# MoE section: earlier first hidden turn, the first small-expert gather split over two stream steps, and the last job's output scattered in plain float32

A Trainium2 kernel in raw Bass, reviewed for correctness before it was run.

## The reference

~~~python
import jax, jax.numpy as jnp
from jax import lax
import numpy as np
D_MODEL = 1024
BATCH = 1
SEQ = 256
DEPTH = 2
N_A_LAYERS = DEPTH // 2
RET_HEADS = D_MODEL // 256
RET_DK = 256
RET_DV = 512
RET_CHUNK = 128
ATT_HEADS = D_MODEL // 128
ATT_HD = 128
MOBA_BLOCK = 256
MOBA_TOPK = 3
MOBA_QCHUNK = 16
D_FF = 2816
N_EXPERTS = 8
MOE_TOP_K = 2
D_FF_EXPERT = 3584
ALPHA = (2 * DEPTH) ** 0.25
BETA = (8 * DEPTH) ** -0.25
LN_EPS = 1e-5
GN_EPS = 1e-6
NEG_INF = -1e30
kernel_name = 'hybrid_retnet_moba_yoco_moe'
def layer_norm(x, g, b):
    xf = x.astype(jnp.float32)
    mu = jnp.mean(xf, -1, keepdims=True)
    var = jnp.mean(jnp.square(xf - mu), -1, keepdims=True)
    return ((xf - mu) * lax.rsqrt(var + LN_EPS) * g + b).astype(x.dtype)
def swiglu(x, w_in, w_out):
    gate, up = jnp.split(x @ w_in, 2, axis=-1)
    return (jax.nn.silu(gate) * up) @ w_out
def moe_swiglu(x, router, w_in, w_out):
    B, T, D = x.shape
    xt = x.reshape(B * T, D)
    logits = (xt @ router).astype(jnp.float32)
    top_v, top_i = lax.top_k(logits, MOE_TOP_K)
    top_w = jax.nn.softmax(top_v, axis=-1)
    gates = jnp.sum(jax.nn.one_hot(top_i, N_EXPERTS, dtype=jnp.float32) * top_w[..., None], axis=1)
    out = jnp.zeros_like(xt)
    for e in range(N_EXPERTS):
        out = out + gates[:, e:e + 1].astype(x.dtype) * swiglu(xt, w_in[e], w_out[e])
    return out.reshape(B, T, D)
def retention(x, w_in, gn_g, gn_b, w_out):
    B, T, _ = x.shape
    H, DK, DV, C = RET_HEADS, RET_DK, RET_DV, RET_CHUNK
    n = T // C
    q, k, v, g = jnp.split(x @ w_in, [H * DK, 2 * H * DK, 2 * H * DK + H * DV], axis=-1)
    def to_chunks(t, d):
        return t.astype(jnp.float32).reshape(B, n, C, H, d).transpose(1, 0, 3, 2, 4)
    qc = to_chunks(q, DK)
    kc = to_chunks(k * DK ** -0.5, DK)
    vc = to_chunks(v, DV)
    lg = jnp.log1p(-jnp.exp2(-5.0 - jnp.arange(H, dtype=jnp.float32)))
    i = jnp.arange(C)
    rel = i[:, None] - i[None, :]
    inner_decay = jnp.where(rel >= 0, jnp.exp(jnp.maximum(rel, 0) * lg[:, None, None]), 0.0)
    q_decay = jnp.exp((i + 1) * lg[:, None])[..., None]
    k_decay = jnp.exp((C - 1 - i) * lg[:, None])[..., None]
    chunk_decay = jnp.exp(C * lg)[:, None, None]
    def step(state, inp):
        qi, ki, vi = inp
        att = jnp.einsum('bhid,bhjd->bhij', qi, ki) * inner_decay
        y = (jnp.einsum('bhij,bhjv->bhiv', att, vi)
             + jnp.einsum('bhid,bhdv->bhiv', qi * q_decay, state))
        state = state * chunk_decay + jnp.einsum('bhjd,bhjv->bhdv', ki * k_decay, vi)
        return state, y
    s0 = jnp.zeros((B, H, DK, DV), jnp.float32)
    _, ys = lax.scan(step, s0, (qc, kc, vc))
    y = ys.transpose(1, 0, 3, 2, 4).reshape(B, T, H, DV)
    mu = jnp.mean(y, -1, keepdims=True)
    var = jnp.mean(jnp.square(y - mu), -1, keepdims=True)
    yn = ((y - mu) * lax.rsqrt(var + GN_EPS)).reshape(B, T, H * DV) * gn_g + gn_b
    return (jax.nn.silu(g) * yn.astype(x.dtype)) @ w_out
def shared_kv(h, kv_w):
    B, T, _ = h.shape
    k, v = jnp.split(h @ kv_w, 2, axis=-1)
    nb = -(-T // MOBA_BLOCK)
    pad = nb * MOBA_BLOCK - T
    def to_heads(t):
        t = t.reshape(B, T, ATT_HEADS, ATT_HD).transpose(0, 2, 1, 3)
        return jnp.pad(t, ((0, 0), (0, 0), (0, pad), (0, 0)))
    kp, vp = to_heads(k), to_heads(v)
    k_mean = kp.reshape(B, ATT_HEADS, nb, MOBA_BLOCK, ATT_HD).mean(axis=3)
    return kp, vp, k_mean
def moba_attention(x, w_q, w_out, kp, vp, k_mean):
    B, T, _ = x.shape
    H, HD, BL = ATT_HEADS, ATT_HD, MOBA_BLOCK
    nb = k_mean.shape[2]
    ks = min(MOBA_TOPK, nb)
    scale = HD ** -0.5
    slopes = jnp.exp2(-8.0 / H * (jnp.arange(H, dtype=jnp.float32) + 1.0))
    q = (x @ w_q).reshape(B, T, H, HD).transpose(0, 2, 1, 3)
    gate = jnp.einsum('bhtd,bhnd->bhtn', q, k_mean).astype(jnp.float32)
    qblk = jnp.arange(T) // BL
    past = jnp.arange(nb)[None, :] < qblk[:, None]
    _, sel = lax.top_k(jnp.where(past, gate, NEG_INF), ks)
    kb = kp.reshape(B, H, nb, BL, HD)
    vb = vp.reshape(B, H, nb, BL, HD)
    gather = jax.vmap(jax.vmap(lambda blocks, ix: blocks[ix]))
    offs = jnp.arange(BL)
    def attend(c):
        t0 = c * MOBA_QCHUNK
        blk = t0 // BL
        tq = t0 + jnp.arange(MOBA_QCHUNK)
        qc = lax.dynamic_slice_in_dim(q, t0, MOBA_QCHUNK, axis=2)
        ic = lax.dynamic_slice_in_dim(sel, t0, MOBA_QCHUNK, axis=2)
        kg, vg = gather(kb, ic), gather(vb, ic)
        sg = jnp.einsum('bhqd,bhqnkd->bhqnk', qc, kg).astype(jnp.float32) * scale
        kpos = ic[..., None] * BL + offs
        dist_g = (tq[None, None, :, None, None] - kpos).astype(jnp.float32)
        sg = sg - slopes[None, :, None, None, None] * dist_g
        sg = jnp.where((ic < blk)[..., None], sg, NEG_INF)
        ko = lax.dynamic_slice_in_dim(kp, blk * BL, BL, axis=2)
        vo = lax.dynamic_slice_in_dim(vp, blk * BL, BL, axis=2)
        so = jnp.einsum('bhqd,bhkd->bhqk', qc, ko).astype(jnp.float32) * scale
        opos = blk * BL + offs
        dist_o = (tq[:, None] - opos[None, :]).astype(jnp.float32)
        so = so - slopes[None, :, None, None] * dist_o[None, None]
        so = jnp.where((opos[None, :] <= tq[:, None])[None, None], so, NEG_INF)
        s_all = jnp.concatenate([sg.reshape(B, H, MOBA_QCHUNK, ks * BL), so], axis=-1)
        p = jax.nn.softmax(s_all, axis=-1).astype(vp.dtype)
        pg = p[..., :ks * BL].reshape(B, H, MOBA_QCHUNK, ks, BL)
        po = p[..., ks * BL:]
        return (jnp.einsum('bhqnk,bhqnkd->bhqd', pg, vg)
                + jnp.einsum('bhqk,bhkd->bhqd', po, vo))
    outs = lax.map(attend, jnp.arange(T // MOBA_QCHUNK))
    o = outs.transpose(1, 0, 3, 2, 4).reshape(B, T, H * HD)
    return o @ w_out
def setup_inputs(seed: int = 0) -> dict:
    key = jax.random.key(seed)
    ks = jax.random.split(key, 16)
    D = D_MODEL
    n_a = N_A_LAYERS
    n_b = DEPTH - n_a
    n_dense = (DEPTH + 1) // 2
    n_moe = DEPTH // 2
    qk_w = RET_HEADS * RET_DK
    v_w = RET_HEADS * RET_DV
    def nrm(k, shape, scale):
        return jax.random.normal(k, shape, jnp.float32) * scale
    x = nrm(ks[0], (BATCH, SEQ, D), 1.0)
    ln_g = 1.0 + nrm(ks[1], (DEPTH, 2, D), 0.02)
    ln_b = nrm(ks[2], (DEPTH, 2, D), 0.02)
    col_scale = jnp.concatenate([jnp.ones((2 * qk_w,), jnp.float32),
                                 jnp.full((v_w,), BETA, jnp.float32),
                                 jnp.ones((v_w,), jnp.float32)])
    ret_w_in = nrm(ks[3], (n_a, D, 2 * qk_w + 2 * v_w), D ** -0.5) * col_scale
    ret_gn_g = 1.0 + nrm(ks[4], (n_a, v_w), 0.02)
    ret_gn_b = nrm(ks[5], (n_a, v_w), 0.02)
    ret_w_out = nrm(ks[6], (n_a, v_w, D), BETA * v_w ** -0.5)
    kv_scale = jnp.concatenate([jnp.ones((D,), jnp.float32), jnp.full((D,), BETA, jnp.float32)])
    kv_w = nrm(ks[7], (D, 2 * ATT_HEADS * ATT_HD), D ** -0.5) * kv_scale
    moba_w_q = nrm(ks[8], (n_b, D, ATT_HEADS * ATT_HD), D ** -0.5)
    moba_w_out = nrm(ks[9], (n_b, ATT_HEADS * ATT_HD, D), BETA * D ** -0.5)
    ffn_w_in = nrm(ks[10], (n_dense, D, 2 * D_FF), D ** -0.5)
    ffn_w_out = nrm(ks[11], (n_dense, D_FF, D), BETA * D_FF ** -0.5)
    moe_router = nrm(ks[12], (n_moe, D, N_EXPERTS), D ** -0.5)
    moe_w_in = nrm(ks[13], (n_moe, N_EXPERTS, D, 2 * D_FF_EXPERT), D ** -0.5)
    moe_w_out = nrm(ks[14], (n_moe, N_EXPERTS, D_FF_EXPERT, D), BETA * D_FF_EXPERT ** -0.5)
    return {'x': x, 'ln_g': ln_g, 'ln_b': ln_b,
            'ret_w_in': ret_w_in, 'ret_gn_g': ret_gn_g, 'ret_gn_b': ret_gn_b, 'ret_w_out': ret_w_out,
            'kv_w': kv_w, 'moba_w_q': moba_w_q, 'moba_w_out': moba_w_out,
            'ffn_w_in': ffn_w_in, 'ffn_w_out': ffn_w_out,
            'moe_router': moe_router, 'moe_w_in': moe_w_in, 'moe_w_out': moe_w_out}
def reference(x, ln_g, ln_b, ret_w_in, ret_gn_g, ret_gn_b, ret_w_out, kv_w, moba_w_q, moba_w_out,
              ffn_w_in, ffn_w_out, moe_router, moe_w_in, moe_w_out):
    h = x
    kp = vp = k_mean = None
    for layer in range(DEPTH):
        if layer < N_A_LAYERS:
            mix = retention(h, ret_w_in[layer], ret_gn_g[layer], ret_gn_b[layer], ret_w_out[layer])
        else:
            j = layer - N_A_LAYERS
            mix = moba_attention(h, moba_w_q[j], moba_w_out[j], kp, vp, k_mean)
        h = layer_norm(ALPHA * h + mix, ln_g[layer, 0], ln_b[layer, 0])
        if layer % 2 == 0:
            f = swiglu(h, ffn_w_in[layer // 2], ffn_w_out[layer // 2])
        else:
            f = moe_swiglu(h, moe_router[layer // 2], moe_w_in[layer // 2], moe_w_out[layer // 2])
        h = layer_norm(ALPHA * h + f, ln_g[layer, 1], ln_b[layer, 1])
        if layer == N_A_LAYERS - 1:
            kp, vp, k_mean = shared_kv(h, kv_w)
    return h
_drawn_inputs = setup_inputs
def setup_inputs(seed=0):
    import zlib
    import numpy as np
    out = dict(_drawn_inputs(seed))
    spreads = {}
    factors = {'ret_gn_g': 7.605, 'ret_gn_b': 8.0}
    for name, (base, spread) in spreads.items():
        noise = np.random.default_rng([zlib.crc32(name.encode()), seed]).standard_normal(out[name].shape)
        drawn = base * np.exp(spread * noise) if base else spread * noise
        out[name] = __import__('jax').numpy.asarray(drawn.astype(out[name].dtype))
    for name, factor in factors.items():
        out[name] = (out[name] * factor).astype(out[name].dtype)
    return out
~~~

## The kernel before

This version passed the check below.

Parts that the change does not touch are left out, as marked.

~~~python
import math
from contextlib import ExitStack
import concourse.bass as bass
import concourse.mybir as mybir
ALU = mybir.AluOpType
ACT = mybir.ActivationFunctionType
AX = mybir.AxisListType
F32 = mybir.dt.float32
F32R = mybir.dt.float32r
U32 = mybir.dt.uint32
I32 = mybir.dt.int32
P = 128
BANK = 512
RAW = 6
SPLIT = 3
AHEAD = 3
UNIT = 2048
PIECES = 4
WARM = (10, 12)
ROUTER_WARM = (12, 3, 5, 3)
ALIGN = 512
LN_EPS, GN_EPS = 1e-5, 1e-6
NEVER = 3e38
def build(nc, x, ln_g, ln_b, ret_w_in, ret_gn_g, ret_gn_b, ret_w_out, kv_w, moba_w_q, moba_w_out,
          ffn_w_in, ffn_w_out, moe_router, moe_w_in, moe_w_out, out):
    _, SEQ, D = x.shape
    T = SEQ // P
    KD = D // P
    DEPTH = ln_g.shape[0]
    ALPHA = (2 * DEPTH) ** 0.25
    RH = D // 256
    VW = ret_w_out.shape[1]
    DV = VW // RH
    RIN = ret_w_in.shape[2]
    AH = D // P
    FF = ffn_w_out.shape[1]
    FB = 256
    NFB = FF // FB
    EX = moe_router.shape[2]
    EFF = moe_w_out.shape[2]
    NEB = EFF // BANK
    assert T == 2 and KD == 8 and DV == BANK and NFB % 2 == 1 and EX == 8
    U_RET_IN = 0
    U_RET_OUT = U_RET_IN + RIN // BANK * 2
    U_FFN = U_RET_OUT + VW // P // 2
    U_KVQ = U_FFN + 3 * NFB
    U_ATT_OUT = U_KVQ + 3 * D // BANK * 2
    U_MOE = U_ATT_OUT + KD // 2
    MRAW = 8
    MSPLIT = 4
    JOB_UNITS = 42
    JOBS = EX
    W = 2 * BANK
    BLOCK_UNITS = [4, 4, 4, 2]
    BIG_STREAM = [(part, b, q) for part, b in (("gate", 0), ("up", 0), ("gate", 1), ("out", 0), ("up", 1), ("gate", 2),
# ... lines 56 to 58 left out
    HALF = P // 2
    POSITION = [0, 4, 1, 5, 2, 6, 3, 7]
    FIRST_SMALL = 4
    SMALL = [position >= FIRST_SMALL for position in POSITION]
    BIGS, SMALLS = SMALL.count(False), SMALL.count(True)
    FIRST_KEY = 1 << 14
    assert not SMALL[0] and SMALL[-1]
    BIG_SILU = {3: (0, 0), 4: (0, 1), 11: (1, 0), 12: (1, 1), 23: (2, 0), 24: (2, 1), 33: (3, 0)}
    BIG_MUL = {7: (0, 0), 8: (0, 1), 19: (1, 0), 20: (1, 1), 31: (2, 0), 32: (2, 1), 35: (3, 0)}
    BIG_TURN = {8: (0, 0), 10: (0, 1), 20: (1, 0), 22: (1, 1), 32: (2, 0), 34: (2, 1), 37: (3, 0)}
    BIG_LO = {9: (0, 0), 11: (0, 1), 21: (1, 0), 23: (1, 1), 33: (2, 0), 35: (2, 1), 38: (3, 0)}
    def units_of(j, part, b):
        return [(j, part, b, q) for q in range(BLOCK_UNITS[b])]
    LAST = len(BLOCK_UNITS) - 1
    STREAM, START = [], {}
# ... lines 74 to 88 left out
            if end:
                STREAM += small_out[mid:] + units_of(small, "out", b)
    END = {(j, part, b): n for n, (j, part, b, q) in enumerate(STREAM)}
    assert len(STREAM) == len(set(STREAM)) == JOBS * JOB_UNITS
    BIG_BLOCKS = [(j, b) for j in range(0, JOBS, 2) for b in range(LAST + 1)]
    SMALL_BLOCKS = [(j + 1, b) for j, b in BIG_BLOCKS]
    BIG_HALVES = [(j, b, half) for j, b in BIG_BLOCKS for half in range(BLOCK_UNITS[b] // 2)]
    SILU_AT = {END[j, "gate", b] + half: (j, b, half) for j, b, half in BIG_HALVES}
    MUL_AT = {END[j, "up", b] + half: (j, b, half) for j, b, half in BIG_HALVES}
    TURN_AT = {END[j, "up", b] + 2 + half: (j, b, half) for j, b, half in BIG_HALVES}
    LO_AT = {END[j, "up", b] + 3 + half: (j, b, half) for j, b, half in BIG_HALVES}
    GATE_AT = {END[j, "gate", b]: (j, b) for j, b in SMALL_BLOCKS}
    GATE_TURN_AT = {END[j, "gate", b] + 1: (j, b) for j, b in SMALL_BLOCKS}
    GATE_SUM_AT = {END[j, "gate", b] + (1 if b == LAST else 2): (j, b) for j, b in SMALL_BLOCKS}
    SMALL_SILU_AT = {END[j, "gate", b] + (2 if b == LAST else 3): (j, b) for j, b in SMALL_BLOCKS}
    UP_AT = {END[j, "up", b]: (j, b) for j, b in SMALL_BLOCKS}
    UP_TURN_AT = {END[j, "up", b] + 1: (j, b) for j, b in SMALL_BLOCKS}
    SMALL_MUL_AT = {END[j, "up", b] + 1: (j, b) for j, b in SMALL_BLOCKS}
    SMALL_HI_AT = {END[j, "up", b] + 1: (j, b) for j, b in SMALL_BLOCKS}
    SMALL_LO_AT = {END[j, "up", b] + 2: (j, b) for j, b in SMALL_BLOCKS}
    GATHER_AT = {START[j, b] + i: (pair, k) for pair in range(1, JOBS // 2)
                 for k, (j, b, i) in enumerate([(2 * pair - 2, 1, 6), (2 * pair - 2, 1, 8), (2 * pair - 2, 1, 9),
                                                (2 * pair - 2, 2, 6), (2 * pair - 2, 2, 8), (2 * pair - 2, 2, 9),
                                                (2 * pair - 2, 3, 3), (2 * pair - 2, 3, 5)])}
    SEL_AT = {START[j - j % 2, 2] + 1 + 2 * (j % 2): j for j in range(JOBS)}
    Y_AT = {END[j, "out", LAST] + j % 2: j for j in range(JOBS - 1)}
    SCATTER_AT = {END[j, "out", LAST] + (4 + 4 * t if SMALL[j] else 3 + 3 * t): (j, t) for j in range(JOBS - 2) for t in range(T)}
    SCATTER_AT.update({END[JOBS - 2, "out", LAST] + 3 + t: (JOBS - 2, t) for t in range(T)})
    ADD_AT = {n + 1: jt for n, jt in SCATTER_AT.items()}
    FIRST_GATHER = 5
    assert len(GATHER_AT) == KD * (JOBS // 2 - 1) and max(ADD_AT) == len(STREAM) and max(SMALL_LO_AT) < len(STREAM)
    QK_DRAINED = 4 + RH
    DR_XT = [0, QK_DRAINED + RH, QK_DRAINED + RH + 4, QK_DRAINED + RH + 14]
    FILLED_XT = [0, 4, 8, 12]
    ret_in = ret_w_in.rearrange("a (k p) n -> p (a k) n", p=P)
    ret_out = ret_w_out.rearrange("a (k p) n -> p (a k) n", p=P)
    kv_in = kv_w.rearrange("(k p) n -> p k n", p=P)
    q_in = moba_w_q.rearrange("a (k p) n -> p (a k) n", p=P)
    att_out = moba_w_out.rearrange("a (k p) n -> p (a k) n", p=P)
# ... lines 128 to 134 left out
    KVQ_DRAINED = DR_XT[2] + 4
    LAST_SUM = [U_FFN - 1, U_KVQ - 1, U_MOE - 1]
    IN_SLOTS = 24
    QK_UNITS = 8
    ctx = ExitStack()
    with ctx:
        def sem(name):
            return ctx.enter_context(nc.semaphore(name))
# ... lines 143 to 216 left out
        wlo_more, _ = place("wlo_more", [P, UNIT], F32R)
        xg_small = [place(f"xg_small{i}", [P, KD, P], F32R)[0] for i in range(2)]
        act4, act4_at = place("act4", [P, W])
        rows4, _ = place("rows4", [P, W], at=act4_at)
        act_small, _ = place("act_small", [P, BANK], at=past_at)
        gT_hi, gT_at = place("gT_hi", [P, 8, P], F32R)
        gT_last, _ = place("gT_last", [P, 4, P], F32R, at=gT_at + 4 * P * 4)
        gT_lo, gT_lo_at = place("gT_lo", [P, 8, P], F32R)
        gT_small, gT_small_at = place("gT_small", [P, 8, P], F32R)
        y_hi_last, _ = place("y_hi_last", [P, D], F32R, at=gT_lo_at)
        y_lo_last, _ = place("y_lo_last", [P, D], F32R, at=gT_small_at)
        sel, _ = place("sel", [P, 2, T, 2 * P], F32R)
        selT = [place(f"selT{i}", [P, T * P], F32R)[0] for i in range(2)]
        logits, _ = place("logits", [P, T, EX])
        top, _ = place("top", [P, T, 8])
        top_i, _ = place("top_i", [P, T, 8], U32)
        top_f, _ = place("top_f", [P, 2, T])
        hot, _ = place("hot", [P, 2, T, EX])
        hot_w, _ = place("hot_w", [P, 2, T, EX])
        member, _ = place("member", [P, T, EX])
# ... lines 237 to 251 left out
        ps = ctx.enter_context(nc.psum_tensor("ps", [P, 8, BANK], F32))
# ... lines 253 to 355 left out
        def unit_done(eng, u, r):
            eng.wait_ge(unit_used, number(u + 1, r))
        def bank(n, k):
            return ps[:, n, :].rearrange("p (k n) -> p k n", k=k)
        def score_banks(pair):
# ... lines 361 to 371 left out
        def write_hi(act, u, r, src):
            if u >= SPLIT:
                act.wait_ge(unit_used, number(u - SPLIT + 1, r))
            nc.scalar.activation(whi[:, u % SPLIT, :], src, ACT.Copy).then_inc(hi_done, 1)
        def split_lo(dve, u, r=0):
            write_lo(dve, u, r, raw[:, u % RAW, :])
# ... lines 378 to 381 left out
        MOE_UNITS = JOBS * JOB_UNITS
        U_AGAIN = U_MOE + MOE_UNITS
# ... lines 384 to 397 left out
        def again_landed(eng, p, i):
            eng.wait_ge(landed[i % RAW], 16 * (landings(i % RAW, MOE_UNITS) + i // RAW + 1) + 16 * (JOB_UNITS // RAW) * p)
        def moe_source(part, b, q, e):
            if part == "out":
# ... lines 402 to 424 left out
        GATHERS = gathers(JOBS // 2)
        BIG_COPIES = KD * (JOBS // 2 - 1)
# ... lines 427 to 502 left out
        def _(pool):
# ... lines 504 to 552 left out
            pool.iota(iota_twice[:, :, :], pattern=[[0, 2], [1, HALF]], base=1, channel_multiplier=0,
                      allow_small_or_imprecise_dtypes=True).then_inc(moe_tables, 1)
            pool.tensor_tensor(merge[:, :], ident[:, 0:HALF], ident[:, HALF:P], ALU.add).then_inc(moe_tables, 1)
            pool.iota(key_low[:, :], pattern=[[-1, EX]], base=EX - 1, channel_multiplier=0,
                      allow_small_or_imprecise_dtypes=True).then_inc(moe_tables, 1)
            pool.memset(capacity[:, 0:FIRST_SMALL], float(P)).then_inc(moe_tables, 1)
            pool.memset(capacity[:, FIRST_SMALL:EX], float(HALF)).then_inc(moe_tables, 1)
            pool.memset(key_limit[:, 0:1], float(FIRST_KEY + EX * (P + 1))).then_inc(moe_tables, 1)
            pool.memset(key_limit[:, 1:FIRST_SMALL], float(EX * (P + 1))).then_inc(moe_tables, 1)
            pool.memset(key_limit[:, FIRST_SMALL:EX], float(EX * (HALF + 1))).then_inc(moe_tables, 1)
            pool.wait_ge(moe_tables, 8)
            pool.memset(key_low[:, 0:1], float(FIRST_KEY + EX - 1)).then_inc(moe_tables, 1)
# ... lines 565 to 579 left out
            for pair in range(1, JOBS // 2):
                if pair >= 2:
                    pool.wait_ge(selT_done, 2 * pair - 2)
                for t in range(T):
                    for j in (2 * pair, 2 * pair + 1):
                        select(pair, t, SMALL[j], POSITION[j])
            pool.wait_ge(unit_used, U_MOE + END[JOBS - 2, "up", 1] + 1)
            load_ln(3)
        @block.scalar
        def _(act):
            def drain_xT(n, t):
                for g in (2 * t, 2 * t + 1):
                    c = 4 * (g % 2)
                    act.wait_ge(filled, FILLED_XT[n] + g + 1)
                    nc.scalar.activation(xT_hi[:, c:c + 4, t * P:(t + 1) * P], bank(x_bank(n, t) + g % 2, 4),
                                         ACT.Copy).then_inc(act_drained, 1)
            def drain_block(u, r, dst, at):
                unit_done(act, u, r)
                nc.scalar.activation(dst, ps[:, at, :], ACT.Copy).then_inc(act_drained, 1)
            def drain_columns(u, dst, at):
                unit_done(act, u, 0)
                nc.scalar.activation(dst, bank(at, 2), ACT.Copy).then_inc(act_drained, 1)
            def drain_zT_hi(n):
                head, t = n // T, n % T
                act.wait_ge(zT_done, n + 1)
                nc.scalar.activation(zT_hi[:, 4 * head:4 * head + 4, t * P:(t + 1) * P], bank(7, 4),
                                     ACT.Copy).then_inc(zT_hi_done, 1)
            def norm_squares(n, t):
                act.wait_ge(ln_mean, T * n + t + 1)
# ... lines 609 to 642 left out
            for i in range(PIECES):
                w = slice(i * UNIT // PIECES, (i + 1) * UNIT // PIECES)
                act.wait_ge(first_piece[i] if i < PIECES - 1 else landed[0], 16)
                nc.scalar.activation(whi[:, 0, w], raw[:, 0, w], ACT.Copy).then_inc(first_hi if i < PIECES - 1 else hi_done, 1)
            for u in range(1, AHEAD):
                split_hi(act, u)
# ... lines 649 to 675 left out
            def drain_fT(b, buf=0):
                if b is None:
                    act.wait_ge(fT_done, 1)
                    nc.scalar.activation(fT_hi[:, buf], bank(2, 2), ACT.Copy).then_inc(fT_hi_done, 1)
                else:
                    act.wait_ge(f_mul, b + 1)
                    nc.scalar.activation(fT_hi[:, buf].rearrange("p c n -> p (c n)"), hid2[:, :],
                                         ACT.Copy).then_inc(fT_hi_done, 1)
            def ffn_pair(r, first=False, last=False):
                for half in range(2):
# ... lines 686 to 705 left out
            def copy_pT(head):
                act.wait_ge(pT_done, head + 1)
                nc.scalar.activation(pT[:, 0, :], ps[:, 6, 0:3 * P], ACT.Copy).then_inc(pT_act, 1)
            for s in range(12):
                u, pair = U_KVQ + s, (s - 2) // 2
# ... lines 711 to 721 left out
            for pair in range(AH // 2):
# ... lines 723 to 727 left out
                nc.scalar.activation(xT_hi[:, 2 * pair:2 * pair + 2, :], bank(pair % 2, 2),
                                     ACT.Copy).then_inc(oT_hi_done, 1)
                if pair == 2:
                    split_hi(act, U_ATT_OUT + AHEAD)
            def drain_router_xT(t):
                act.wait_ge(filled, FILLED_XT[3] + 2 * t + 1)
                nc.scalar.activation(xT[:, 0:4, t * P:(t + 1) * P], bank(6, 4), ACT.Copy).then_inc(act_drained, 1)
            def split_h(t):
                act.wait_ge(h_ready, rows_ready(2, t, 1))
                nc.scalar.activation(h_hi[:, t, :], h[:, t, :], ACT.Copy).then_inc(h_hi_done, 1)
            load_sqrt()
            norm_squares(2, 0)
# ... lines 740 to 750 left out
            def copy_first():
                for g in (0, 2):
                    act.wait_ge(gathered_first, g + 1)
                    nc.scalar.activation(xg_big[0][:, 2 * g:2 * g + 2, :, :].rearrange("p k s n -> p (k s n)"),
                                         ps[:, 4 + g, :], ACT.Copy).then_inc(first_act, 1)
            def moe_hi(n):
                if n < MOE_UNITS:
                    moe_landed(act, n)
                    if n != SPLIT:
                        act.wait_ge(unit_used, U_MOE + n - (MSPLIT if n > SPLIT else SPLIT) + 1)
                    nc.scalar.activation(moe_split(n)[0], moe_raw(n), ACT.Copy).then_inc(hi_done, 1)
            def again_hi(p, i):
                if i < JOB_UNITS:
                    again_landed(act, p, i)
                    act.wait_ge(unit_used, U_AGAIN + i - SPLIT + 1 + JOB_UNITS * p)
                    nc.scalar.activation(whi[:, i % SPLIT, :], raw[:, i % RAW, :], ACT.Copy).then_inc(hi_done, 1)
            def moe_unit_done(n):
                act.wait_ge(unit_used, U_MOE + n + 1)
            def silu_gate(half):
                nc.scalar.activation(act4[:, half * BANK:(half + 1) * BANK], ps[:, half, :], ACT.Silu).then_inc(big_silu, 1)
            def hidden_hi(half, at):
                nc.scalar.activation(gT_hi[:, 4 * half:4 * half + 4, :], bank(at, 4), ACT.Copy).then_inc(big_hi, 1)
            def copy_rows(n):
                if n in GATE_AT:
# ... lines 775 to 777 left out
                    for half in range(BLOCK_UNITS[b] // 2):
                        nc.scalar.activation(rows4[:, half * BANK:(half + 1) * BANK], ps[:, half, :],
                                             ACT.Copy).then_inc(gate_copied, 1)
                if n in UP_AT:
                    j, b = UP_AT[n]
                    moe_unit_done(n)
                    act.wait_ge(gate_turned, blocks(j, b))
                    for half in range(BLOCK_UNITS[b] // 2):
                        nc.scalar.activation(rows4[:, half * BANK:(half + 1) * BANK], ps[:, 2 + half, :],
                                             ACT.Copy).then_inc(up_copied, 1)
            def big_drains(n):
                if n in SILU_AT:
# ... lines 790 to 798 left out
            def small_drains(n):
                if n in GATE_TURN_AT:
# ... lines 801 to 805 left out
                    nc.scalar.activation(act_small[:, 0:c * HALF].rearrange("p (c n) -> p c n", c=c),
                                         turned_gate()[:, 0:c, 1, :], ACT.Copy).then_inc(gate_half, 1)
                if n in SMALL_SILU_AT:
                    j, b = SMALL_SILU_AT[n]
# ... lines 810 to 812 left out
                if n in SMALL_HI_AT:
                    j, b = SMALL_HI_AT[n]
                    c = 2 * BLOCK_UNITS[b]
                    moe_unit_done(n)
                    act.wait_ge(small_mul, blocks(j, b))
                    nc.scalar.activation(gT_small_of(j, b)[:, 0:c, 0:HALF],
                                         act_small[:, 0:c * HALF].rearrange("p (c n) -> p c n", c=c),
                                         ACT.Copy).then_inc(small_hi, 1)
            def copy_selT(j, at):
                act.wait_ge(selT_done, j + 1)
                nc.scalar.activation(selT[1 if at == 7 else j % 2][:, :], ps[:, at, 0:T * P], ACT.Copy).then_inc(selT_ready, 1)
            def copy_first_small():
                for g in range(2):
                    act.wait_ge(gathered, g + 1)
                    nc.scalar.activation(xg_small[0][:, 4 * g:4 * g + 4, :], bank(6 + g, 4),
                                         ACT.Copy).then_inc(small_copied, 1)
            def copy_gathered(pair, k):
                src = ps[:, 1, 0:2 * (P + HALF)].rearrange("p (s n) -> p s n", s=2)
                act.wait_ge(gathered, gathers(pair) + k + 1)
                nc.scalar.activation(xg_big[pair % 2][:, k, :, :], src[:, :, 0:P], ACT.Copy).then_inc(big_copied, 1)
                nc.scalar.activation(xg_small[pair % 2][:, k, :].rearrange("p (s n) -> p s n", s=2), src[:, :, P:P + HALF],
                                     ACT.Copy).then_inc(small_copied, 1)
            def drain_y(done, at, to):
                act.wait_ge(unit_used, done)
                for half in range(2):
                    nc.scalar.activation(to[:, half * BANK:(half + 1) * BANK], ps[:, at + half, :],
                                         ACT.Copy).then_inc(y_hi_done, 1)
            copy_first()
            for n in range(2, MSPLIT):
                moe_hi(n)
            for n in range(MOE_UNITS):
                copy_rows(n)
                moe_hi(n + MSPLIT)
                big_drains(n)
                small_drains(n)
                if n in SEL_AT:
                    copy_selT(SEL_AT[n], 3)
                if n in (1, 5):
                    if n == 1:
                        act.wait_ge(h_split, T)
                        act.wait_ge(filled, FILLED_XT[3] + 4)
                    nc.scalar.activation(h[:, n // 5, :], h[:, n // 5, :], ACT.Copy, scale=ALPHA).then_inc(h_scaled, 1)
                if n == FIRST_GATHER:
                    copy_first_small()
                if n in GATHER_AT:
                    copy_gathered(*GATHER_AT[n])
                if n in Y_AT:
                    j = Y_AT[n]
                    if j > 0:
                        act.wait_ge(scattered, T * j)
                    drain_y(U_MOE + n + 1, 4 + 2 * (j % 2), y_hi[j // 2 % 2])
            drain_y(U_AGAIN, 6, y_hi_last)
            act.wait_ge(over_ready, 1)
            more = act.value_load(over[0:1, 0:1], min_val=0, max_val=1)
            with act.If(more > 0):
                with act.Fori(0, JOBS) as p:
                    for k in range(KD):
                        act.wait_ge(gathered, GATHERS + k + 1 + KD * p)
                        nc.scalar.activation(xg_again[:, k, :, :].rearrange("p s n -> p (s n)"), ps[:, 7, 0:2 * P],
                                             ACT.Copy).then_inc(big_copied, 1)
                    copy_selT(JOBS + p, 7)
                    for i in range(AHEAD):
                        again_hi(p, i)
                    for i in range(JOB_UNITS):
                        again_hi(p, i + AHEAD)
                        if i in BIG_SILU:
                            b, half = BIG_SILU[i]
                            act.wait_ge(unit_used, U_AGAIN + i + 1 + JOB_UNITS * p)
                            act.wait_ge(big_turned, 7 * (BIGS + p) + 2 * b)
                            silu_gate(half)
                        if i in BIG_TURN:
                            b, half = BIG_TURN[i]
                            act.wait_ge(big_turned, 7 * (BIGS + p) + 2 * b + half + 1)
                            hidden_hi(half, 6)
                    drain_y(U_AGAIN + JOB_UNITS + JOB_UNITS * p, 4, y_hi_last)
            load_sqrt()
            for t in range(T):
                norm_squares(3, t)
                norm_std(3, t)
        @block.vector
        def _(dve):
            step = [0]
            def then(ins):
                step[0] += 1
# ... lines 897 to 909 left out
            def drain_columns(u, dst, at, scale):
                unit_done(dve, u, 0)
                nc.vector.tensor_scalar(dst, bank(at, 2), scale, None, ALU.mult).then_inc(dve_drained, 1)
            def norm_mean(n, t):
                if n < 3:
# ... lines 915 to 1021 left out
            def drain_fT(b, buf=0):
                if b is None:
                    dve.wait_ge(fT_hi_done, 1)
                    lo_of(fT_lo[:, buf], bank(2, 2), fT_hi[:, buf]).then_inc(fT_lo_done, 1)
                else:
                    dve.wait_ge(fT_hi_done, b + 1)
# ... lines 1028 to 1107 left out
            def drain_router_xT(t):
                dve.wait_ge(filled, FILLED_XT[3] + 2 * t + 2)
                nc.vector.tensor_copy(xT[:, 4:8, t * P:(t + 1) * P], bank(7, 4)).then_inc(dve_drained, 1)
            def split_h(t):
                dve.wait_ge(h_hi_done, t + 1)
# ... lines 1113 to 1142 left out
            def again_lo(p, i):
                if i < JOB_UNITS:
                    dve.wait_ge(hi_done, U_AGAIN + i + 1 + JOB_UNITS * p)
                    lo_of(wlo[:, i % SPLIT, :], raw[:, i % RAW, :], whi[:, i % SPLIT, :]).then_inc(lo_done, 1)
            top_two(0)
# ... lines 1148 to 1200 left out
            def add_scattered(scatters, t, gate, row_sums=None, at=6):
                dve.wait_ge(scattered, scatters + t + 1)
                nc.vector.scalar_tensor_tensor(out=h[:, t, :], in0=ps[:, at:at + 2, :].rearrange("p b n -> p (b n)"),
                                               scalar=gate, in1=h[:, t, :],
                                               op0=ALU.mult, op1=ALU.add, accum_out=row_sums).then_inc(summed, 1)
            def hidden_lo(half, at):
                lo_of(gT_lo[:, 4 * half:4 * half + 4, :], bank(at, 4), gT_hi[:, 4 * half:4 * half + 4, :]).then_inc(big_lo, 1)
            def times_up(half):
                cols = slice(half * BANK, (half + 1) * BANK)
                nc.vector.tensor_tensor(act4[:, cols], act4[:, cols], ps[:, 2 + half, :], ALU.mult).then_inc(big_mul, 1)
            def big_drains(n):
# ... lines 1212 to 1215 left out
                if n in MUL_AT:
                    j, b, half = MUL_AT[n]
                    dve.wait_ge(unit_used, U_MOE + END[j, "up", b] + 1)
                    dve.wait_ge(big_silu, 7 * (j // 2) + 2 * b + half + 1)
                    times_up(half)
            def small_drains(n):
                if n in SMALL_LO_AT:
# ... lines 1223 to 1226 left out
                    lo_of(gT[:, 0:c, HALF:P], act_small[:, 0:c * HALF].rearrange("p (c n) -> p c n", c=c),
                          gT[:, 0:c, 0:HALF]).then_inc(small_lo, 1)
                if n in GATE_SUM_AT:
                    j, b = GATE_SUM_AT[n]
# ... lines 1231 to 1234 left out
                if n in SMALL_MUL_AT:
# ... lines 1236 to 1239 left out
                    nc.vector.tensor_tensor(act_small[:, 0:w], act_small[:, 0:w], ps[:, 2, 0:w],
                                            ALU.mult).then_inc(small_mul, 1)
            def drain_y(job, at, hi, lo):
                for half in range(2):
                    n = slice(half * BANK, (half + 1) * BANK)
                    dve.wait_ge(y_hi_done, 2 * job + half + 1)
                    lo_of(lo[:, n], ps[:, at + half, :], hi[:, n]).then_inc(y_lo_done, 1)
            for n in range(MOE_UNITS + 1):
                if n == 0:
# ... lines 1249 to 1264 left out
                    drain_y(j, 4 + 2 * (j % 2), y_hi[j // 2 % 2], y_lo[j // 2 % 2])
                if n in ADD_AT:
                    j, t = ADD_AT[n]
                    at = 1 + POSITION[j]
                    dve.wait_ge(h_scaled, T)
                    add_scattered(T * j, t, gate_of[:, t, at:at + 1], at=scatter_bank(j, t))
                big_drains(n)
                small_drains(n)
                moe_lo(n + MSPLIT)
            drain_y(JOBS - 1, 6, y_hi_last, y_lo_last)
            dve.wait_ge(over_ready, 1)
            more = dve.value_load(over[0:1, 0:1], min_val=0, max_val=1)
            with dve.If(more > 0):
                with dve.Fori(0, JOBS) as p:
                    for t in range(T):
                        add_scattered(T * (JOBS - 1) + T * p, t, gate_of[:, t, bass.ds(p, 1)])
                    dve.wait_ge(selT_done, JOBS + p)
                    for t in range(T):
                        nc.vector.tensor_scalar(sel[:, 0, t, 0:P], iota_slot[:, :], slot_of[:, t, bass.ds(EX + p, 1)],
# ... lines 1284 to 1286 left out
                    for i in range(JOB_UNITS):
                        if i in BIG_LO:
                            b, half = BIG_LO[i]
                            dve.wait_ge(big_hi, 7 * (BIGS + p) + 2 * b + half + 1)
                            hidden_lo(half, 6)
                        if i in BIG_MUL:
                            b, half = BIG_MUL[i]
                            dve.wait_ge(unit_used, U_AGAIN + i + 1 + JOB_UNITS * p)
                            dve.wait_ge(big_silu, 7 * (BIGS + p) + 2 * b + half + 1)
                            times_up(half)
                        again_lo(p, i + AHEAD)
                    drain_y(JOBS + p, 4, y_hi_last, y_lo_last)
            jobs = JOBS * more
            for t in range(T):
                add_scattered(T * (JOBS - 1) + T * jobs, t, gate_of[:, t, bass.ds(jobs, 1)], row_sum[:, t:t + 1],
                              6 * (1 - t))
                dve.wait_ge(summed, T * (JOBS - 1) + T * jobs + t + 1)
                norm_mean(3, t)
            for t in range(T):
                norm_end(3, t)
        @block.tensor
        def _(pe):
# ... lines 1309 to 1591 left out
            pe.wait_ge(member_ready, 2)
            pe.matmul(ps[:, 3, 0:EX], before[:, :], member[:, 1, :], start=False, stop=True,
                      skip_group_check=True).then_inc(rank_done, 1)
            def gather_step(k, dst, chosen, w):
                for s, src in enumerate((h_hi, h_lo)):
                    for t in range(T):
                        last = pe.matmul(dst[:, s * w:(s + 1) * w], src[:, t, k * P:(k + 1) * P], chosen[:, t, 0:w],
                                         start=(t == 0), stop=(t == T - 1))
                return last
            def gather_first_small():
                pe.wait_ge(sel_second, T)
                for k in range(KD):
                    last = gather_step(k, ps[:, 6 + k // 4, k % 4 * P:(k % 4 + 1) * P], sel[:, 0, :, P:2 * P], HALF)
                    if k % 4 == 3:
                        last.then_inc(gathered, 1)
            def gather_pair(n):
                pair, k = GATHER_AT[n]
                pe.wait_ge(big_silu, halves(2 * pair - 2, 1 + k // 3))
                if k == 0:
                    pe.wait_ge(sel_ready, 2 * T * pair)
                pe.wait_ge(small_copied, gathers(pair) + k)
                gather_step(k, ps[:, 1, :], sel[:, pair % 2], P + HALF).then_inc(gathered, 1)
            def turn_sel(chosen, at):
                for t in range(T):
                    last = pe.transpose(ps[:, at, t * P:(t + 1) * P], chosen[:, t, :].bitcast(F32), ident[:, :])
                last.then_inc(selT_done, 1)
            def scatter(t, chosen, hi, lo, at):
                for half in range(2):
                    n = slice(half * BANK, (half + 1) * BANK)
                    pe.matmul(ps[:, at + half, :], chosen[:, t * P:(t + 1) * P], hi[:, n], start=True, stop=False)
                    last = pe.matmul(ps[:, at + half, :], chosen[:, t * P:(t + 1) * P], lo[:, n],
                                     start=False, stop=True)
                last.then_inc(scattered, 1)
            def pieces(b, q):
                if b < 3:
                    return [(2 * q + c, half, c * W + half * BANK) for c in range(2) for half in range(2)]
                return [(4 * q + c, 0, c * BANK) for c in range(4)]
            def big_product(part, b, q, x, hi, lo):
                if part == "out":
                    for c in range(2):
                        for half in range(2):
                            w = slice((2 * c + half) * BANK, (2 * c + half + 1) * BANK)
                            last = passes(ps[:, 4 + half, :], gT_hi[:, 2 * q + c, :], gT_lo[:, 2 * q + c, :],
# ... lines 1635 to 1647 left out
            def big_unit(n):
                j, part, b, q = STREAM[n]
                if q == 0 and part == "gate":
# ... lines 1651 to 1655 left out
                    if gathered_by(START[j, b]):
                        pe.wait_ge(small_copied, gathered_by(START[j, b]))
                if q == 0 and part == "up" and blocks(j, b) > 1:
                    pe.wait_ge(small_mul, blocks(j, b) - 1)
# ... lines 1660 to 1676 left out
            def small_unit(n):
                j, part, b, q = STREAM[n]
                hi, lo = moe_split(n)
                if q == 0 and part == "gate":
                    pe.wait_ge(big_silu, halves(j, b))
                    if b == 0:
                        pe.wait_ge(small_copied, gathers(j // 2 + 1) if j > 1 else 2)
                    elif gathered_by(START[j, b]):
                        pe.wait_ge(small_copied, gathered_by(START[j, b]))
                if q == 0 and part == "up":
                    if b == LAST:
# ... lines 1688 to 1733 left out
            for n in range(MOE_UNITS):
                if n < 4:
                    pe.wait_ge((first_act, first_dve)[n % 2], n // 2 + 1)
                if n == 4:
                    pe.wait_ge(experts_sorted, 1)
                if SMALL[STREAM[n][0]]:
                    small_unit(n)
                else:
                    big_unit(n)
                big_turn(n)
                small_turn(n)
                if n == FIRST_GATHER:
                    gather_first_small()
                if n in SCATTER_AT:
                    j, t = SCATTER_AT[n]
                    pe.wait_ge(selT_ready, j + 1)
                    pe.wait_ge(y_lo_done, 2 * j + 2)
                    if t == 1 and j < JOBS - 2:
                        pe.wait_ge(summed, T * j + 1)
                    scatter(t, selT[j % 2], y_hi[j // 2 % 2], y_lo[j // 2 % 2], scatter_bank(j, t))
                if n in SEL_AT:
                    j = SEL_AT[n]
# ... lines 1756 to 1758 left out
                        pe.wait_ge(up_copied, 7 * (j // 2) + 4)
                    turn_sel(sel_of(j), 3)
                if n in GATHER_AT:
                    gather_pair(n)
            pe.wait_ge(over_ready, 1)
            more = pe.value_load(over[0:1, 0:1], min_val=0, max_val=1)
            with pe.If(more > 0):
                with pe.Fori(0, JOBS) as p:
                    pe.wait_ge(selT_ready, JOBS + p)
                    pe.wait_ge(y_lo_done, 2 * JOBS + 2 * p)
                    for t in range(T):
                        scatter(t, selT[1], y_hi_last, y_lo_last, 6)
                        pe.wait_ge(summed, T * (JOBS - 1) + t + 1 + T * p)
                    pe.wait_ge(sel_again, T + T * p)
                    for k in range(KD):
                        gather_step(k, ps[:, 7, :], sel[:, 0], P).then_inc(gathered, 1)
                        pe.wait_ge(big_copied, BIG_COPIES + k + 1 + KD * p)
                    turn_sel(sel[:, 0, :, 0:P], 7)
                    big = BIGS + p
                    for i in range(JOB_UNITS):
                        part, b, q = BIG_STREAM[i]
# ... lines 1780 to 1783 left out
                        if part == "out" and q % 2 == 0:
                            pe.wait_ge(big_lo, 7 * big + 2 * b + q // 2 + 1)
                        pe.wait_ge(lo_done, U_AGAIN + i + 1 + JOB_UNITS * p)
                        big_product(part, b, q, xg_again, whi[:, i % SPLIT, :], wlo[:, i % SPLIT, :])
                        if i in BIG_TURN:
                            b, half = BIG_TURN[i]
                            pe.wait_ge(big_mul, 7 * big + 2 * b + half + 1)
                            pe.wait_ge(big_lo, 7 * big + 2 * b + half)
                            hidden_turn(half, 6)
            jobs = JOBS * more
            pe.wait_ge(y_lo_done, 2 * JOBS + 2 * jobs)
            pe.wait_ge(selT_ready, JOBS + jobs)
            for t in range(T):
                scatter(t, selT[1], y_hi_last, y_lo_last, 6 * (1 - t))
_INS = ['x', 'ln_g', 'ln_b', 'ret_w_in', 'ret_gn_g', 'ret_gn_b', 'ret_w_out', 'kv_w', 'moba_w_q', 'moba_w_out',
        'ffn_w_in', 'ffn_w_out', 'moe_router', 'moe_w_in', 'moe_w_out']
def kernel(**inputs):
    import numpy as np
    import concourse.bacc as bacc
    from concourse.bass_utils import run_bass_kernel_spmd
    nc = bacc.Bacc("TRN2", target_bir_lowering=False, num_devices=1)
    arrays, args = {}, []
    for name in _INS:
        a = np.ascontiguousarray(inputs[name])
        arrays[f"in_{name}"] = a
        args.append(nc.dram_tensor(f"in_{name}", a.shape, mybir.dt.from_np(a.dtype), kind="ExternalInput").ap())
    args.append(nc.dram_tensor("out_h", inputs["x"].shape, F32, kind="ExternalOutput").ap())
# ... lines 1811 to 1814 left out
~~~

## The change

The edit shortens both ends of the expert stream. At the start, the first hidden half is turned and split one unit earlier, and the gather for the first small expert is spread over units 5 and 6. At the end, the last job's output is no longer split into high and low parts. ScalarE copies it once into a float32 tile, and TensorE scatters each half with one float32 matmul as soon as that half is copied, which takes VectorE out of the chain.

~~~diff
--- before.py
+++ after.py
@@ -94,10 +94,10 @@
     SMALL_BLOCKS = [(j + 1, b) for j, b in BIG_BLOCKS]
     BIG_HALVES = [(j, b, half) for j, b in BIG_BLOCKS for half in range(BLOCK_UNITS[b] // 2)]
     SILU_AT = {END[j, "gate", b] + half: (j, b, half) for j, b, half in BIG_HALVES}
     MUL_AT = {END[j, "up", b] + half: (j, b, half) for j, b, half in BIG_HALVES}
-    TURN_AT = {END[j, "up", b] + 2 + half: (j, b, half) for j, b, half in BIG_HALVES}
-    LO_AT = {END[j, "up", b] + 3 + half: (j, b, half) for j, b, half in BIG_HALVES}
+    TURN_AT = {END[j, "up", b] + 2 + half - ((j, b, half) == (0, 0, 0)): (j, b, half) for j, b, half in BIG_HALVES}
+    LO_AT = {END[j, "up", b] + 3 + half - ((j, b, half) == (0, 0, 0)): (j, b, half) for j, b, half in BIG_HALVES}
     GATE_AT = {END[j, "gate", b]: (j, b) for j, b in SMALL_BLOCKS}
     GATE_TURN_AT = {END[j, "gate", b] + 1: (j, b) for j, b in SMALL_BLOCKS}
     GATE_SUM_AT = {END[j, "gate", b] + (1 if b == LAST else 2): (j, b) for j, b in SMALL_BLOCKS}
     SMALL_SILU_AT = {END[j, "gate", b] + (2 if b == LAST else 3): (j, b) for j, b in SMALL_BLOCKS}
@@ -114,9 +114,9 @@
     Y_AT = {END[j, "out", LAST] + j % 2: j for j in range(JOBS - 1)}
     SCATTER_AT = {END[j, "out", LAST] + (4 + 4 * t if SMALL[j] else 3 + 3 * t): (j, t) for j in range(JOBS - 2) for t in range(T)}
     SCATTER_AT.update({END[JOBS - 2, "out", LAST] + 3 + t: (JOBS - 2, t) for t in range(T)})
     ADD_AT = {n + 1: jt for n, jt in SCATTER_AT.items()}
-    FIRST_GATHER = 5
+    FIRST_GATHER = 5, 6
     assert len(GATHER_AT) == KD * (JOBS // 2 - 1) and max(ADD_AT) == len(STREAM) and max(SMALL_LO_AT) < len(STREAM)
     QK_DRAINED = 4 + RH
     DR_XT = [0, QK_DRAINED + RH, QK_DRAINED + RH + 4, QK_DRAINED + RH + 14]
     FILLED_XT = [0, 4, 8, 12]
@@ -222,10 +222,9 @@
         gT_hi, gT_at = place("gT_hi", [P, 8, P], F32R)
         gT_last, _ = place("gT_last", [P, 4, P], F32R, at=gT_at + 4 * P * 4)
         gT_lo, gT_lo_at = place("gT_lo", [P, 8, P], F32R)
         gT_small, gT_small_at = place("gT_small", [P, 8, P], F32R)
-        y_hi_last, _ = place("y_hi_last", [P, D], F32R, at=gT_lo_at)
-        y_lo_last, _ = place("y_lo_last", [P, D], F32R, at=gT_small_at)
+        y_last, _ = place("y_last", [P, D], at=gT_lo_at)
         sel, _ = place("sel", [P, 2, T, 2 * P], F32R)
         selT = [place(f"selT{i}", [P, T * P], F32R)[0] for i in range(2)]
         logits, _ = place("logits", [P, T, EX])
         top, _ = place("top", [P, T, 8])
@@ -820,13 +819,12 @@
                                          ACT.Copy).then_inc(small_hi, 1)
             def copy_selT(j, at):
                 act.wait_ge(selT_done, j + 1)
                 nc.scalar.activation(selT[1 if at == 7 else j % 2][:, :], ps[:, at, 0:T * P], ACT.Copy).then_inc(selT_ready, 1)
-            def copy_first_small():
-                for g in range(2):
-                    act.wait_ge(gathered, g + 1)
-                    nc.scalar.activation(xg_small[0][:, 4 * g:4 * g + 4, :], bank(6 + g, 4),
-                                         ACT.Copy).then_inc(small_copied, 1)
+            def copy_first_small(g):
+                act.wait_ge(gathered, g + 1)
+                nc.scalar.activation(xg_small[0][:, 4 * g:4 * g + 4, :], bank(6 + g, 4),
+                                     ACT.Copy).then_inc(small_copied, 1)
             def copy_gathered(pair, k):
                 src = ps[:, 1, 0:2 * (P + HALF)].rearrange("p (s n) -> p s n", s=2)
                 act.wait_ge(gathered, gathers(pair) + k + 1)
                 nc.scalar.activation(xg_big[pair % 2][:, k, :, :], src[:, :, 0:P], ACT.Copy).then_inc(big_copied, 1)
@@ -851,18 +849,18 @@
                     if n == 1:
                         act.wait_ge(h_split, T)
                         act.wait_ge(filled, FILLED_XT[3] + 4)
                     nc.scalar.activation(h[:, n // 5, :], h[:, n // 5, :], ACT.Copy, scale=ALPHA).then_inc(h_scaled, 1)
-                if n == FIRST_GATHER:
-                    copy_first_small()
+                if n in FIRST_GATHER:
+                    copy_first_small(FIRST_GATHER.index(n))
                 if n in GATHER_AT:
                     copy_gathered(*GATHER_AT[n])
                 if n in Y_AT:
                     j = Y_AT[n]
                     if j > 0:
                         act.wait_ge(scattered, T * j)
                     drain_y(U_MOE + n + 1, 4 + 2 * (j % 2), y_hi[j // 2 % 2])
-            drain_y(U_AGAIN, 6, y_hi_last)
+            drain_y(U_AGAIN, 6, y_last)
             act.wait_ge(over_ready, 1)
             more = act.value_load(over[0:1, 0:1], min_val=0, max_val=1)
             with act.If(more > 0):
                 with act.Fori(0, JOBS) as p:
@@ -883,9 +881,9 @@
                         if i in BIG_TURN:
                             b, half = BIG_TURN[i]
                             act.wait_ge(big_turned, 7 * (BIGS + p) + 2 * b + half + 1)
                             hidden_hi(half, 6)
-                    drain_y(U_AGAIN + JOB_UNITS + JOB_UNITS * p, 4, y_hi_last)
+                    drain_y(U_AGAIN + JOB_UNITS + JOB_UNITS * p, 4, y_last)
             load_sqrt()
             for t in range(T):
                 norm_squares(3, t)
                 norm_std(3, t)
@@ -1270,9 +1268,8 @@
                     add_scattered(T * j, t, gate_of[:, t, at:at + 1], at=scatter_bank(j, t))
                 big_drains(n)
                 small_drains(n)
                 moe_lo(n + MSPLIT)
-            drain_y(JOBS - 1, 6, y_hi_last, y_lo_last)
             dve.wait_ge(over_ready, 1)
             more = dve.value_load(over[0:1, 0:1], min_val=0, max_val=1)
             with dve.If(more > 0):
                 with dve.Fori(0, JOBS) as p:
@@ -1294,9 +1291,8 @@
                             dve.wait_ge(unit_used, U_AGAIN + i + 1 + JOB_UNITS * p)
                             dve.wait_ge(big_silu, 7 * (BIGS + p) + 2 * b + half + 1)
                             times_up(half)
                         again_lo(p, i + AHEAD)
-                    drain_y(JOBS + p, 4, y_hi_last, y_lo_last)
             jobs = JOBS * more
             for t in range(T):
                 add_scattered(T * (JOBS - 1) + T * jobs, t, gate_of[:, t, bass.ds(jobs, 1)], row_sum[:, t:t + 1],
                               6 * (1 - t))
@@ -1597,14 +1593,13 @@
                     for t in range(T):
                         last = pe.matmul(dst[:, s * w:(s + 1) * w], src[:, t, k * P:(k + 1) * P], chosen[:, t, 0:w],
                                          start=(t == 0), stop=(t == T - 1))
                 return last
-            def gather_first_small():
+            def gather_first_small(g):
                 pe.wait_ge(sel_second, T)
-                for k in range(KD):
-                    last = gather_step(k, ps[:, 6 + k // 4, k % 4 * P:(k % 4 + 1) * P], sel[:, 0, :, P:2 * P], HALF)
-                    if k % 4 == 3:
-                        last.then_inc(gathered, 1)
+                for k in range(4):
+                    last = gather_step(4 * g + k, ps[:, 6 + g, k * P:(k + 1) * P], sel[:, 0, :, P:2 * P], HALF)
+                last.then_inc(gathered, 1)
             def gather_pair(n):
                 pair, k = GATHER_AT[n]
                 pe.wait_ge(big_silu, halves(2 * pair - 2, 1 + k // 3))
                 if k == 0:
@@ -1621,8 +1616,11 @@
                     pe.matmul(ps[:, at + half, :], chosen[:, t * P:(t + 1) * P], hi[:, n], start=True, stop=False)
                     last = pe.matmul(ps[:, at + half, :], chosen[:, t * P:(t + 1) * P], lo[:, n],
                                      start=False, stop=True)
                 last.then_inc(scattered, 1)
+            def scatter_rows(t, half, at):
+                return pe.matmul(ps[:, at + half, :], selT[1][:, t * P:(t + 1) * P].bitcast(F32),
+                                 y_last[:, half * BANK:(half + 1) * BANK], start=True, stop=True)
             def pieces(b, q):
                 if b < 3:
                     return [(2 * q + c, half, c * W + half * BANK) for c in range(2) for half in range(2)]
                 return [(4 * q + c, 0, c * BANK) for c in range(4)]
@@ -1741,10 +1739,10 @@
                 else:
                     big_unit(n)
                 big_turn(n)
                 small_turn(n)
-                if n == FIRST_GATHER:
-                    gather_first_small()
+                if n in FIRST_GATHER:
+                    gather_first_small(FIRST_GATHER.index(n))
                 if n in SCATTER_AT:
                     j, t = SCATTER_AT[n]
                     pe.wait_ge(selT_ready, j + 1)
                     pe.wait_ge(y_lo_done, 2 * j + 2)
@@ -1764,11 +1762,13 @@
             more = pe.value_load(over[0:1, 0:1], min_val=0, max_val=1)
             with pe.If(more > 0):
                 with pe.Fori(0, JOBS) as p:
                     pe.wait_ge(selT_ready, JOBS + p)
-                    pe.wait_ge(y_lo_done, 2 * JOBS + 2 * p)
+                    pe.wait_ge(y_hi_done, 2 * JOBS + 2 * p)
                     for t in range(T):
-                        scatter(t, selT[1], y_hi_last, y_lo_last, 6)
+                        for half in range(2):
+                            last = scatter_rows(t, half, 6)
+                        last.then_inc(scattered, 1)
                         pe.wait_ge(summed, T * (JOBS - 1) + t + 1 + T * p)
                     pe.wait_ge(sel_again, T + T * p)
                     for k in range(KD):
                         gather_step(k, ps[:, 7, :], sel[:, 0], P).then_inc(gathered, 1)
@@ -1790,12 +1790,14 @@
                             pe.wait_ge(big_mul, 7 * big + 2 * b + half + 1)
                             pe.wait_ge(big_lo, 7 * big + 2 * b + half)
                             hidden_turn(half, 6)
             jobs = JOBS * more
-            pe.wait_ge(y_lo_done, 2 * JOBS + 2 * jobs)
             pe.wait_ge(selT_ready, JOBS + jobs)
             for t in range(T):
-                scatter(t, selT[1], y_hi_last, y_lo_last, 6 * (1 - t))
+                for half in range(2):
+                    pe.wait_ge(y_hi_done, 2 * JOBS - 1 + half + 2 * jobs)
+                    last = scatter_rows(t, half, 6 * (1 - t))
+                last.then_inc(scattered, 1)
 _INS = ['x', 'ln_g', 'ln_b', 'ret_w_in', 'ret_gn_g', 'ret_gn_b', 'ret_w_out', 'kv_w', 'moba_w_q', 'moba_w_out',
         'ffn_w_in', 'ffn_w_out', 'moe_router', 'moe_w_in', 'moe_w_out']
 def kernel(**inputs):
     import numpy as np
~~~

## The check

The check is the build for the chip, then a run in the instruction-level simulator with its race detector on. The run must end, and the outputs must be finite and agree with the reference within bounds. The ways it can end:

A. it passes
B. a data race: two accesses to the same memory (SBUF, PSUM or DRAM) that nothing orders, a PSUM bank conflict among them
C. a semaphore race: a wait that different increments can meet, or an increment or clear that is not ordered with a wait and can change what the wait sees
D. deadlock or hang: instructions wait on each other for ever, whether the build finds the cycle, the simulator stops, or the run times out
E. NaN or inf turns up in an output or on the way
F. wrong values: finite, but they differ from the reference by more than the check allows
G. a read of memory that was never written or still holds another tile's data, or an access out of bounds
H. the build refuses the kernel: no space, an operand or instruction that the hardware rules do not allow, or a check of the builder such as low-precision accumulation
I. the chip stops the program with an error

## The review, before the run

**Tail scatter, PSUM banks 6 and 7.** The last small job's result lies in banks 6 and 7. ScalarE drains it by half in `drain_y(U_AGAIN, 6, y_last)`, one `y_hi_done` per half. `Y_AT` covers seven jobs, so the count is 14 before this drain, 15 after bank 6 and 16 after bank 7.

TensorE waits for `2 * JOBS - 1 + half + 2 * jobs`, which is 15 and then 16 with `jobs` = 0. It writes bank 6 after 15, while ScalarE may still read bank 7, and bank 7 only after 16. VectorE no longer reads y from these banks. With `jobs` = 8 the waits are 31 and 32, against 16 + 16 increments. One engine makes all increments in order, so no wait is ambiguous.

**Tail scatter, banks 0 and 1 (least trusted).** The removed `pe.wait_ge(y_lo_done, 2 * JOBS + 2 * jobs)` also showed that VectorE had left its main loop, including the adds of job `JOBS - 2`. The last add sits at `n == len(STREAM)`, and nothing in the new tail waits for it.

- The t = 1 scatter goes to `6 * (1 - t)` = 0, so banks 0 and 1. This is safe only if `scatter_bank(JOBS - 2, t)` never returns 0.
- That function is not shown. Job `JOBS - 2` issues both scatters without a `summed` wait between them, so its two bank pairs must differ. Banks 6 and 7 still hold the last job's sum, which leaves 0, 2 and 4. The natural layout is 4 and 2, with 0 kept for the tail. If 0 is one of the two, this is a PSUM race.
- The other readers of banks 0 and 1 are the last small gate turn's drains. They precede `small_lo`, which the last out units should wait for.

**`y_last` memory.** It is 1024 × 4 = 4096 bytes at `gT_lo_at`, the place and size of the old `y_hi_last`. ScalarE writes it after `unit_used` reaches `U_AGAIN`, so all TensorE reads of `gT_lo` are done. In the overflow loop, VectorE's next write to `gT_lo` follows `big_hi`, which follows a TensorE turn issued after the scatter.

**Counts left on `y_lo_done`.** It now stops at 14. The visible waits are `2 * j + 2` with j at most 6, so 14 suffices. The overflow loop now waits on `y_hi_done` at 16 + 2p, and each trip adds 2. `scattered` still rises once per t.

**Dtypes and numerics.** `selT[1]...bitcast(F32)` and `y_last` are both float32 and the output is one 512-column bank. The same bitcast already feeds `pe.transpose`. A 0/1 matrix times float32 should lose no accuracy against the high/low pair. All 128 rows are copied from PSUM, so nothing unwritten is read.

**First small gather.** `gather_first_small(0)` fills bank 6 at unit 5 and `(1)` fills bank 7 at unit 6. Columns `(4 * g + k)` and destinations match the old loop. `gathered` still ends at 2 and `small_copied` at 2. The first gather's copies out of banks 6 and 7 are covered by the `first_act` / `first_dve` waits before unit 4. A deadlock would need the small gate to start at or before unit 6. The stream appends whole parts, four units of gate and four of up, so it should start at 8.

**Earlier turn.** With `END[0, "up", 0]` = 7, the turn moves from 9 to 8 and the low part from 10 to 9; half 1 stays at 10 and 11. No dictionary key collides and the order of halves is unchanged. VectorE multiplies half 0 at step 7 after unit 7, so a `big_mul` wait of 1 can be met. ScalarE's copy at step 8 and VectorE's split at step 9 follow in order. The bank in the main loop is not shown; half 0 of the up bank is free once its multiply is done. The overflow loop already uses the 8, 10 / 9, 11 pattern.

The hidden bank function remains the one real doubt; the visible bank choice speaks for a disjoint layout.

Chances: A 64%, B 23%, C 2%, D 4%, E 1%, F 2%, G 1%, H 2%, I 1%.

Forecast: A.

## The result

The version failed with a data race.

~~~text
RaceCondition: Single-core race (core 0)
READ(h_52) without proper synchronization with prior op WRITE(h_52) which is DVE instruction #785, but this READ is only synchronized with DVE instructions through #784.
Prior Instruction I-8909 : DVE TensorScalarPtr wait:S[scattered]>=13 out=[dt.float32@h_52_set:[[2048, 128], [1, 1024]]] in=[dt.float32@ps_set+2048:[[4096, 128], [1, 1024]], dt.float32@gate_of_137_set+4:[[18, 128], [1, 1]], dt.float32@h_52_set:[[2048, 128], [1, 1024]]] op0=AluOpType.mult reverse0=False op1=AluOpType.add reverse1=False apply_transpose=False is_tensor_scalar_addr=False is_scalar_tensor_tensor=True is_tensor_tensor_scan=False negate_second_output=False  update:S[summed]++1
Current Instruction I-9199 : DVE TensorScalarPtr out=[dt.float32@h_52_set:[[2048, 128], [1, 1024]], dt.float32@row_sum_58_set:[[2, 128], [1, 1]]] in=[dt.float32@ps_set+3072:[[4096, 128], [1, 1024]], dt.float32@gate_of_137_set:R[DVE_tmp_9202][[18, 128], [1, 1]], dt.float32@h_52_set:[[2048, 128], [1, 1024]]] op0=AluOpType.mult reverse0=False op1=AluOpType.add reverse1=False apply_transpose=False is_tensor_scalar_addr=False is_scalar_tensor_tensor=True is_tensor_tensor_scan=False negate_second_output=False  update:S[summed]++1
~~~

## The repair

A later version passed the same check. Against the failing version:

~~~diff
--- before.py
+++ after.py
@@ -1267,18 +1267,19 @@
                     dve.wait_ge(h_scaled, T)
                     add_scattered(T * j, t, gate_of[:, t, at:at + 1], at=scatter_bank(j, t))
                 big_drains(n)
                 small_drains(n)
                 moe_lo(n + MSPLIT)
             dve.wait_ge(over_ready, 1)
             more = dve.value_load(over[0:1, 0:1], min_val=0, max_val=1)
             with dve.If(more > 0):
                 with dve.Fori(0, JOBS) as p:
+                    dve.wait_ge(summed, T * (JOBS - 1) + T * p)
                     for t in range(T):
                         add_scattered(T * (JOBS - 1) + T * p, t, gate_of[:, t, bass.ds(p, 1)])
                     dve.wait_ge(selT_done, JOBS + p)
                     for t in range(T):
                         nc.vector.tensor_scalar(sel[:, 0, t, 0:P], iota_slot[:, :], slot_of[:, t, bass.ds(EX + p, 1)],
                                                 None, ALU.is_equal).then_inc(sel_again, 1)
                     for i in range(AHEAD):
                         again_lo(p, i)
                     for i in range(JOB_UNITS):
@@ -1287,18 +1288,19 @@
                             dve.wait_ge(big_hi, 7 * (BIGS + p) + 2 * b + half + 1)
                             hidden_lo(half, 6)
                         if i in BIG_MUL:
                             b, half = BIG_MUL[i]
                             dve.wait_ge(unit_used, U_AGAIN + i + 1 + JOB_UNITS * p)
                             dve.wait_ge(big_silu, 7 * (BIGS + p) + 2 * b + half + 1)
                             times_up(half)
                         again_lo(p, i + AHEAD)
             jobs = JOBS * more
+            dve.wait_ge(summed, T * (JOBS - 1) + T * jobs)
             for t in range(T):
                 add_scattered(T * (JOBS - 1) + T * jobs, t, gate_of[:, t, bass.ds(jobs, 1)], row_sum[:, t:t + 1],
                               6 * (1 - t))
                 dve.wait_ge(summed, T * (JOBS - 1) + T * jobs + t + 1)
                 norm_mean(3, t)
             for t in range(T):
                 norm_end(3, t)
         @block.tensor
         def _(pe):
~~~

## Which parts matter

Each of these was run through the same check:

- only the part of the repair at lines 1276 to 1276 (from `for t in range(T):`) of the failing version: failed with a data race, as before
- only the part of the repair at lines 1296 to 1296 (from `for t in range(T):`) of the failing version: passed the check

## Why

**The fault.** The two instructions in the message are both `add_scattered` calls on VectorE. That function reads and rewrites the accumulator: `in1=h[:, t, :]`, output `h[:, t, :]`.

- The prior write waits for `scattered` at 13, which is `scatters + t + 1` with `T * j` = 12 and t = 0. It is job 6, row block 0. The other operands agree: `gate_of` at offset 4 is `1 + POSITION[6]`, and `ps` at element 2048 is bank 4.
- The current read has the `row_sum` output and reads `ps` at 3072, which is bank 6 = `6 * (1 - t)` for t = 0. It is the first add of the tail, also on `h[:, 0, :]`.

So this is a read-after-write on one engine with no wait between the two that proves the write complete. For two such VectorE instructions, program order alone does not satisfy the race detector.

**How the order was lost.** Before the change it went round through TensorE. VectorE's `drain_y(JOBS - 1, 6, y_hi_last, y_lo_last)` came after the last main-loop add and raised `y_lo_done` to 16. TensorE's tail waited with `pe.wait_ge(y_lo_done, 2 * JOBS + 2 * jobs)`, then scattered. The tail add waits for `scattered` at 15. That wait therefore also proved that the adds of job 6 had finished.

The change deleted the two `drain_y` calls after VectorE's main loop (the one inside it stays) and both waits on `y_lo_done` after TensorE's main loop. TensorE's tail now waits on `selT_ready` and on `y_hi_done` from ScalarE. The wait on `summed` in TensorE's main loop skips job 6: `if t == 1 and j < JOBS - 2`. So `scattered` at 15 no longer proves that the add of job 6 is complete: the message puts what the tail add knows of VectorE at instruction #784, and the add of job 6 for t = 0, #785, lies just beyond. What #784 is does not appear.

Only t = 0 is exposed. Before the tail's second add, the existing `dve.wait_ge(summed, T * (JOBS - 1) + T * jobs + t + 1)` has waited for 15, which covers both adds of job 6.

**The repair.** `dve.wait_ge(summed, T * (JOBS - 1) + T * jobs)` before the tail loop waits for 14 when `jobs` is 0. Seven jobs with two adds each give exactly 14 increments, all by VectorE, so the wait means that every main-loop add has completed. Alone, this line passed the check. It is a real wait on the producer's completion, so it cures the fault.

The other line, `dve.wait_ge(summed, T * (JOBS - 1) + T * p)` inside `dve.Fori`, failed as before when tried alone. It sits in the branch taken only when `more` is above 0. The failing run evidently did not take that branch. There, the first loop add would read `h[:, 0, :]` in the same unordered way, and the message names the tail add instead.

By reading, the loop line closes that same hazard at p = 0. Later adds in the loop are ordered through TensorE's `pe.wait_ge(summed, T * (JOBS - 1) + t + 1 + T * p)`. A run that takes the branch is not shown (not run).

**What has nothing to do with it.** The earlier turn (`TURN_AT`, `LO_AT`), the split `FIRST_GATHER` and the float32 matmuls of `scatter_rows` were left alone by the repair, and the check passed. The tail's write into banks 0 and 1 was left alone too.

## On a chip

Probably little harm: the Trainium skill, "VectorE: DVE Perf Modes", reports stale same-engine reads on trn2 when no semaphore lies between consecutive Vector instructions, but says that one intervening Vector op removed it, and here the job 6 add for t = 1 lies between. That is a measurement, not a guarantee; a stale read would drop part of job 6's contribution from row block 0. No run on a chip is shown.

## The review in hindsight

The review saw the lost order. It wrote that the removed wait "also showed that VectorE had left its main loop, including the adds of job `JOBS - 2`", and that "nothing in the new tail waits for it".

The next step was right about PSUM but too narrow: "This is safe only if `scatter_bank(JOBS - 2, t)` never returns 0." It asked only what the adds read from PSUM, not what they write. `h` is nowhere in the review, so the order among VectorE's own adds was not checked.

The printed `add_scattered` has `h[:, t, :]` as both `in1` and output. The tail's own `dve.wait_ge(summed, ...)` before `norm_mean` shows that this kernel orders VectorE against itself with semaphores. Asking what orders the tail add for t = 0 after the add of job 6 leads to `scattered` at 15, and from there to `y_hi_done` and `selT_ready`, neither of which covers those adds.

The 23% on B was given for a PSUM conflict, which is not what failed. The guess that job 6 keeps off bank 0 fits the message for t = 0, which shows bank 4.

## What to carry to other kernels

When a change takes an engine out of a dependency chain, list everything the removed wait proved, including that engine's own earlier instructions. An accumulator in SBUF that VectorE reads and rewrites, such as `h`, needs a wait or an explicit drain that proves the earlier update complete before the next one, even on that engine, and the order may have come round through another engine. Check the first trip of a tail loop separately, because a wait placed after the update in the loop body does not order the first trip's update, and check each path of a runtime branch.
